# A change to a kernel

A Trainium2 kernel in raw Bass. Each change is traced through the code before it is run; then its result is given, and at the end why.

## The inputs

From the reference program:

~~~python
D_MODEL = 1024
BATCH = 1
SEQ = 256
DEPTH = 1
CONV_WIDTH = 512
CONV_KERNEL = 31
N_HEADS = 8
QK_NOPE_DIM = 64
QK_ROPE_DIM = 32
V_HEAD_DIM = 64
Q_LORA_RANK = 384
KV_LORA_RANK = 256
ROPE_THETA = 10000.0
Q_BLOCK = 128
QK_HEAD_DIM = QK_NOPE_DIM + QK_ROPE_DIM
MLA_WIDTH = N_HEADS * V_HEAD_DIM
D_FF = 2816
FFN_KERNEL = 3
N_BRANCHES = 2
NORM_EPS = 1e-6
IN_SPLITS = (2 * CONV_WIDTH, Q_LORA_RANK, KV_LORA_RANK, QK_ROPE_DIM, N_BRANCHES * D_MODEL)
D_IN = 2 * CONV_WIDTH + Q_LORA_RANK + KV_LORA_RANK + QK_ROPE_DIM + N_BRANCHES * D_MODEL
DEPTH_2 = 2
CHUNK = 64
RMS_EPS = 1e-6
POOL_WINDOWS = (2, 4, 8, 16)
N_POOL_GROUPS = len(POOL_WINDOWS)
POOL_WIDTH = D_MODEL // 2
POOL_GROUP = POOL_WIDTH // N_POOL_GROUPS
CONV_CH = D_MODEL // 2
CONV_K = 3
MIX_IN0 = POOL_WIDTH + 3 * CONV_CH
HEAD_DIM = 64
N_Q_HEADS = D_MODEL // HEAD_DIM
N_KV_HEADS = 2
Q_PER_KV = N_Q_HEADS // N_KV_HEADS
WINDOW = 128
WINDOW_CHUNKS = -(-WINDOW // CHUNK)
N_BUCKETS = 32
MAX_DISTANCE = 128
def setup_inputs(seed=0):
    out = dict(first_inputs(seed))
    for name, value in second_inputs(seed + 1).items():
        if name != "x":
            out[name + "_2"] = value
    return out
def setup_inputs(seed=0):
    import zlib
    import numpy as np
    out = dict(_drawn_inputs(seed))
    spreads = {}
    factors = {'conv_ln_b': 2.702,
     'q_norm_g': 8.0,
     'kv_norm_g': 3.246,
     'ev_norm_ffn_2': 3.09,
     'od_norm_mix_2': 3.952,
     'od_sinks_2': 64.0,
     'od_b_o_2': 10.242,
     'od_norm_ffn_2': 2.67,
     'final_norm_2': 23.222,
     'od_b_qkv_2': 3.76}
    for name, (base, spread) in spreads.items():
        noise = np.random.default_rng([zlib.crc32(name.encode()), seed]).standard_normal(out[name].shape)
        drawn = base * np.exp(spread * noise) if base else spread * noise
        out[name] = __import__('jax').numpy.asarray(drawn.astype(out[name].dtype))
    for name, factor in factors.items():
        out[name] = (out[name] * factor).astype(out[name].dtype)
    return out
~~~

## The kernel

This version passes the check below. Parts that the changes do not touch are left out, as marked.

~~~python
import concourse.bass as bass
from concourse import mybir
from contextlib import ExitStack
import numpy as np
P = 128
T = 256
D = 1024
KD = D // P
CW = 512
TAPS = 31
PADC = TAPS // 2
QR, KVR = 384, 256
# ... lines 13 to 15 left out
NH2 = 16
# ... lines 17 to 26 left out
class Plan:
# ... lines 28 to 36 left out
    def put(self, width, matrix, row, cols):
        if self.used + width > GW:
            self.fresh()
        off = self.used
        self.fill[-1].append((off, width, matrix, row, cols))
        self.used += width
        return len(self.fill) - 1, off
    def tile(self, matrix, ktiles, cols, whole=True):
        if whole and self.used + P * ktiles > GW:
            self.fresh()
        self.jobs.append([(*self.put(P, matrix, k * P, cols), k) for k in range(ktiles)])
def spread(first, count, before=0, after=0):
    return [-1] * before + list(range(first, first + count)) + [-1] * after
def make_plan():
# ... lines 51 to 115 left out
    at["mix"] = len(p.jobs)
# ... lines 117 to 130 left out
    at["k2"] = len(p.jobs)
    for kv in range(2):
        p.tile("od_w_qkv_2", KD, spread(1024 + kv * 64, 64) * 2)
    at["v2"] = len(p.jobs)
    p.tile("od_w_qkv_2", KD, spread(1152, P))
    at["q2"] = len(p.jobs)
# ... lines 137 to 142 left out
AT = PLAN.at
# ... lines 144 to 166 left out
def release_points():
    out, closed = {}, 0
    for n, mine, ends_job, ends_granule in PIECES:
        if ends_granule and not ends_job:
            closed += 1
        if ends_granule:
            out[mine[0][0]] = ("job", n + 1) if ends_job else ("granule", closed)
# ... lines 174 to 186 left out
PARAMS = [("norm1_g", 8), ("conv_dw_w", 4 * TAPS), ("conv_dw_b", 4), ("conv_ln_g", 4), ("conv_ln_b", 4),
          ("b_conv_out", 8), ("q_norm_g", 3), ("kv_norm_g", 2), ("norm2_g", 8), ("ffn_dw_w", 3 * 2 * NF),
          ("ffn_dw_b", 2 * NF), ("norm_f_g", 8), ("ev_norm_mix_2", 8), ("ev_pool_scale_2", 4),
          ("ev_conv_w_2", 12), ("ev_norm_ffn_2", 8), ("od_norm_mix_2", 8), ("bq", 8), ("bk", 2), ("bv", 1),
# ... lines 191 to 213 left out
def program(nc, wall, x_d, params_d, consts_d, pos_d, onehot_d, relb_d, poolw_d, recip_d, fgain_d,
            mgain_d, scratch, rows_in, rows_out, out_d):
    f32, f32r, i32 = mybir.dt.float32, mybir.dt.float32r, mybir.dt.int32
    ACT, ALU, AX = mybir.ActivationFunctionType, mybir.AluOpType, mybir.AxisListType
    MUL, ADD, SUB, MAX = ALU.mult, ALU.add, ALU.subtract, ALU.max
    ctx = ExitStack()
    with ctx:
# ... lines 221 to 228 left out
        def sem(name):
            return ctx.enter_context(nc.semaphore(name))
# ... lines 231 to 234 left out
        ah = place("ah", [P, KD, T], f32r)
        al = place("al", [P, KD, T], f32r)
# ... lines 237 to 240 left out
        rstd = place("rstd", [P, T], f32)
        rlat = place("rlat", [P, T], f32)
        rsq = place("rsq", [P, T], f32)
        ssum = place("ssum", [P, T], f32)
        var = place("var", [P, T], f32)
# ... lines 246 to 250 left out
        nsk = place("nsk", [P, NH2], f32)
# ... lines 252 to 293 left out
        relb = place("relb", [32, NH2], f32, 13 * KB + 768)
        ttab = place("ttab", [NH2, 384], f32, 14 * KB)
        pre = place("pre", [P, 2, T], f32, 0)
        z = place("z", [P, 4, T + 2], f32, 2 * KB)
        zc = place("zc", [P, 4, T], f32, 6 * KB + 128)
# ... lines 299 to 304 left out
        KX = 384
        oh2 = place("oh2", [P, KD, T], f32r, 0)
        ol2 = place("ol2", [P, KD, T], f32r, 8 * KB)
        btab = place("btab", [P, NH2, KX], f32, 24 * KB)
        q2 = place("q2", [P, KD, T], f32, 48 * KB)
        k2 = place("k2", [P, 4, T], f32, 56 * KB)
        v2 = place("v2", [P, 2, 512], f32, 60 * KB)
        kk = place("kk", [P, 3, T], f32, 64 * KB)
        s2 = place("s2", [P, 2, 2, KX], f32, 64 * KB)
        p2T = place("p2T", [P, 2, 2, KX], f32, 16 * KB)
# ... lines 315 to 351 left out
        before = con[:, CC["before"]:CC["before"] + P]
        first_row = con[:, CC["first_row"]:CC["first_row"] + 2 * NE]
        rows0 = mgain[:, D:D + P]
        def pcol(name, i):
            return par[:, COL[name] + i:COL[name] + i + 1]
# ... lines 357 to 368 left out
        var2_done, rsq_done, rstd_sqrt = sem("var2_done"), sem("rsq_done"), sem("rstd_sqrt")
# ... lines 370 to 380 left out
        gate_sig, glu_done, gates_sig = sem("gate_sig"), sem("glu_done"), sem("gates_sig")
        conv_step, xc_done, xn_done = sem("conv_step"), sem("xc_done"), sem("xn_done")
        ang_ready, rope_sin, rope_ready = sem("ang_ready"), sem("rope_sin"), sem("rope_ready")
        ang_step = sem("ang_step")
        s_done, neg_done, exp_done, prob_done = sem("s_done"), sem("neg_done"), sem("exp_done"), sem("prob_done")
        max_done = sem("max_done")
        keys_zeroed, key_biased, query_biased = sem("keys_zeroed"), sem("key_biased"), sem("query_biased")
        value_biased = sem("value_biased")
        tr_done, pt_done, pv_done = sem("tr_done"), sem("pt_done"), sem("pv_done")
        x_new, biased, pads_set = sem("x_new"), sem("biased"), sem("pads_set")
        pre_done, z_done, u_copied = sem("pre_done"), sem("z_done"), sem("u_copied")
        pooled_done, pool_mm, yb_done = sem("pooled_done"), sem("pool_mm"), sem("yb_done")
# ... lines 393 to 398 stand in the diff
        rank_done, slot_mm, flag_ready, idx_ready = sem("rank_done"), sem("slot_mm"), sem("flag_ready"), sem("idx_ready")
        sel_ready = sem("sel_ready")
        zeros_set, rows_zeroed, dispatched = sem("zeros_set"), sem("rows_zeroed"), sem("dispatched")
        xg_loaded, xgt_mm, xg_hi, xg_lo = sem("xg_loaded"), sem("xgt_mm"), sem("xg_hi"), sem("xg_lo")
        gu_done, parts_used = sem("gu_done"), sem("parts_used")
        silu_done, prod_done = sem("silu_done"), sem("prod_done")
        t_done, at_hi, at_lo = sem("t_done"), sem("at_hi"), sem("at_lo")
        y_out, y_stored, y_last = sem("y_out"), sem("y_stored"), sem("y_last")
        row_back = [sem(f"row_back{i}") for i in range(4)]
        gains_loaded, added = sem("gains_loaded"), sem("added")
        fin_sq, fin_var, fin_std = sem("fin_sq"), sem("fin_var"), sem("fin_std")
        fin_rstd, fin_out, stored = sem("fin_rstd"), sem("fin_out"), sem("stored")
# ... lines 411 to 413 left out
        def wait_drained(eng, n):
            if n in TAKEN:
                eng.wait_ge(x_new, TAKEN[n])
            else:
                eng.wait_ge(drained[n % 4], ON_BANK[n])
        def jb(n):
            return bank[n % 4][:, 0:T]
        def wait_release(eng, g):
            kind, count = RELEASE[g]
            eng.wait_ge(jobs_done if kind == "job" else granules_used, count)
        @block.sync
        def _(sp):
# ... lines 426 to 438 left out
            def load_expert(E, back):
                for j in range(2, BODY + 2):
                    g = GD + j
                    if j == 12:
                        sp.wait_ge(y_out, E * 2 + 2)
                        sp.dma_start(rows_out[bass.ds(E * P, P), :], ysb[:]).then_inc(y_stored, 16)
                    if j == 20:
                        sp.wait_ge(dispatched, 64)
                        sp.wait_ge(xgt_mm, E * 2 + 2)
                        sp.dma_start(xgt[:], rows_in[bass.ds(E * P + 2 * P, P), :]).then_inc(xg_loaded, 16)
                    sp.wait_ge(lo_done, E * BODY + (GS + j - NW + 1))
                    sp.dma_start(wraw[:, g % NW, :],
                                 wall[bass.ds(E * BODY + (g - back * BODY), 1), :, :].rearrange("g p n -> (g p) n")
# ... lines 452 to 469 left out
        def _(pool):
            pool.memset(ones[:], 1.0).then_inc(ones_set, 1)
            steps = [0]
            def add(dst, a, b, done):
                nc.gpsimd.tensor_tensor(dst, a, b, ADD).then_inc(done, 1)
            def sum_squares(first):
                for c in range(1, KD):
                    pool.wait_ge(sq_done, first + c + 1)
                    if c == 1:
                        if steps[0]:
                            pool.wait_ge(stat_done, STAT_OF[first])
# ... lines 481 to 497 left out
            angle(po.tensor_scalar(a1, a0, float(1 / (2 * np.pi)), MAGIC, MUL, ADD))
# ... lines 499 to 503 left out
            for part in (c1, c2, c3):
                angle(po.tensor_scalar(a2, a1, -part, None, MUL))
                angle(po.tensor_tensor(a0, a2, a0, ADD))
# ... lines 507 to 511 left out
            po.tensor_scalar(a2, a2, -1.0, float(np.pi / 2), MUL, ADD).then_inc(ang_ready, 1)
# ... lines 513 to 540 left out
            pool.dma_start(scratch.rearrange("q h r -> h q r"),
                           ttab[:].rearrange("h (a r) -> h a r", a=1).broadcast_to([NH2, P, 384])
                           ).then_inc(table_rep, 16)
            for c in range(KD):
# ... lines 545 to 553 left out
                if c == 0:
                    nc.gpsimd.tensor_copy(rlat[:], sq2[:, 0, :]).then_inc(summed2, 1)
                else:
                    pool.wait_ge(summed2, c)
                    add(rlat[:], rlat[:], sq2[:, c % 2, :], summed2)
# ... lines 559 to 562 left out
            pool.memset(pb_[:, 0:16], 0.0).then_inc(edges_set, 1)
            pool.wait_ge(late, 32)
            pool.wait_ge(edges_set, 1)
# ... lines 566 to 570 left out
            for q in range(4):
                i = 3 - q
                pool.wait_ge(u_copied, q + 1)
                src, dst = pu[:, i, :], pa
                for step in range(i + 1):
                    sh = 1 << step
                    window(nc.gpsimd.tensor_tensor(dst[:, 16:PP], src[:, 16:PP], src[:, 16 - sh:PP - sh], ADD))
                    src, dst = dst, (pb_ if dst is pa else pa)
                window(nc.gpsimd.tensor_tensor(dst[:, 16:PP], src[:, 16:PP], recip[:, i, :], MUL))
                nc.gpsimd.tensor_tensor(pooled[:, i, :], dst[:, 16:PP], pu[:, i, 16:PP], SUB).then_inc(pooled_done, 1)
                pool.wait_ge(pooled_done, q + 1)
            for name in ("h4", "od"):
                sum_squares(SQ[name])
            pool.wait_ge(table_rep, 16)
# ... lines 585 to 598 stand in the diff
            pool.wait_ge(idx_ready, 1)
            for t in range(2):
                pool.wait_ge(h_rows, t + 1)
                for r in range(2):
                    i = 2 * t + r
                    pool.indirect_dma_start(out=rows_in, out_offset=bass.IndirectOffsetOnAxis(ap=idx[:, i:i + 1], axis=0),
                                            in_=htm[:, t, :], in_offset=None).then_inc(dispatched, 16)
            pool.wait_ge(dispatched, 64)
            pool.wait_ge(y_last, 16)
            for t in range(2):
                for r, dst in enumerate((yrow1, yrow2)):
                    i = 2 * t + r
                    pool.indirect_dma_start(out=dst[:, t, :], out_offset=None, in_=rows_out,
                                            in_offset=bass.IndirectOffsetOnAxis(ap=idx[:, i:i + 1], axis=0)
                                            ).then_inc(row_back[i], 16)
        @block.tensor
        def _(pe):
# ... lines 616 to 625 left out
            def piece(i, xh, xl, ready=None, moving=None):
# ... lines 627 to 630 left out
                for g, off, k in tiles:
# ... lines 632 to 639 left out
                    else:
                        t = slice(moving * P, moving * P + P)
# ... lines 642 to 645 left out
                elif ends_granule:
                    mm.then_inc(granules_used, 1)
            at_piece = [0]
            def job(n, xh, xl, ready=None, moving=None):
                while at_piece[0] < len(PIECES) and PIECES[at_piece[0]][0] == n:
                    piece(at_piece[0], xh, xl, ready, moving)
                    at_piece[0] += 1
# ... lines 653 to 694 left out
            def squares(n, first):
                sums([sq[:, c, :] for c in range(n)], lambda c: (sq_done, first + c + 1))
# ... lines 697 to 699 left out
            first = lambda k: (h_lo, k + 1)
# ... lines 701 to 703 left out
            for n in range(2, AT["latent"] + 5):
                job(n, ah, al, first)
            pe.wait_ge(con_loaded, 32)
            for n in range(5, 7):
                job(AT["latent"] + n, ah, al)
            squares(3, SQ["q"])
            job(GJ[0], ah, al)
            squares_kv = [sq[:, 3 + c, :] for c in range(2)]
            sums(squares_kv, lambda c: (sq_done, SQ["kv"] + c + 1))
            for j in range(1, 5):
                job(GJ[j], ah, al)
# ... lines 715 to 761 left out
            for i in range(KD):
                job(AT["mla_out"] + i, oh, ol, lambda k: (o_lo, k + 1))
            for i in range(KD):
                job(AT["conv_out"] + i, lnh, lnl, lambda k: (ln_lo, k + 1))
            for i in range(KD):
                job(AT["w_out"] + i, mh, ml, lambda k: (m_lo, k + 1))
            job_pair(AT["up1"], ah, al, lambda k: (h_lo, KD + k + 1))
            summed_squares(2)
            for i in range(2, 2 * NF):
                job(AT["up1"] + i, ah, al)
            pe.wait_ge(table_loaded, 32)
            nc.tensor.matmul(bank[6][0:NH2, 0:384], relb[:, :], onehot[:, :], start=True, stop=True).then_inc(table_mm, 1)
            for i in range(KD):
                job(AT["down1"] + i, fh, fl, lambda k: (f_lo, k + 1))
            job_pair(AT["mix"], ah, al, lambda k: (h_lo, 2 * KD + k + 1))
# ... lines 777 to 780 left out
            nc.tensor.matmul(bank[7][:, T:2 * T], ones[:], rlat[:], start=True, stop=True).then_inc(stat_done, 1)
            stat[0] += 1
            for i in range(2, 8):
                job(AT["mix"] + i, ah, al)
# ... lines 785 to 792 left out
            for q in range(4):
                job(AT["mix"] + 8 + 2 * q, ah, al)
                if q >= 2:
                    pool_mix(q - 2)
                job(AT["mix"] + 9 + 2 * q, ah, al)
# ... lines 798 to 821 left out
            for i in range(2, KD):
                job(AT["mix_out"] + i, mh, ml)
            job_pair(AT["up2"], ah, al, lambda k: (h_lo, 3 * KD + k + 1))
            summed_squares(4)
            for i in range(2, 2 * NF):
                job(AT["up2"] + i, ah, al)
            for i in range(KD):
                job(AT["down2"] + i, fh, fl, lambda k: (f_lo, NF + k + 1))
            job_pair(AT["k2"], ah, al, lambda k: (h_lo, 4 * KD + k + 1))
            summed_squares(5)
            for i in range(2, 2):
                job(AT["k2"] + i, ah, al)
            job(AT["v2"], ah, al)
# ... lines 835 to 839 left out
            def scores2(p):
                wait_drained(pe, AT["q2"] + p)
                pe.wait_ge(query_biased, p + 1)
                if p:
                    pe.wait_ge(biased, p)
                for a in range(2):
                    kk = k2[:, 2 * (p // 4) + a, :]
                    nc.tensor.matmul(bank[4 + a][:, 0:P], q2[:, p, 0:P], kk[:, 0:P], start=True, stop=True)
                    mm = nc.tensor.matmul(bank[4 + a][:, P:KX], q2[:, p, P:T], kk, start=True, stop=True)
                mm.then_inc(s_done, 1)
# ... lines 850 to 855 left out
            def weigh2(p):
                pe.wait_ge(pt_done, NH1 + 2 * p + 2)
                pe.wait_ge(o_lo, 4 + p)
                vs = [v2[:, kt, (2 * (p // 4) + a) * P:(2 * (p // 4) + a + 1) * P] for a in range(2) for kt in range(2)]
# ... lines 860 to 862 left out
                for a in range(2):
                    nc.tensor.matmul(bank[7][:, P:T], vs[2 * a], pt[:, a, P:T], start=(a == 0), stop=False)
                    mm = nc.tensor.matmul(bank[7][:, P:T], vs[2 * a + 1], pt[:, a, T:KX], start=False, stop=(a == 1))
                mm.then_inc(pv_done, 1)
            def output(i, k0, k1):
                n = AT["w_o"] + i
                if k0 == 0:
                    wait_drained(pe, n - 4)
                for g, off, k in PLAN.jobs[n][k0:k1]:
                    once(lo_done, TURN[g] + 1)
                    once(o_lo, 4 + k + 1)
                    s = TURN[g] % NS
                    mm = three(jb(n), whi[:, s, off:off + P], wlo[:, s, off:off + P], oh2[:, k, :], ol2[:, k, :],
                               k == 0, k == KD - 1)
# ... lines 877 to 897 stand in the diff
                    output(0, 4, 6); output(1, 4, 6)
            weigh2(KD - 1)
            output(2, 5, 6); output(3, 5, 6)
            for i in range(4):
                output(i, 6, KD)
            def by_token(k):
                pe.wait_ge(x_new, TAKEN[AT["w_o"] + k])
                for t in range(2):
                    mm = nc.tensor.matmul(bank[6 + t][:, 0:NE], xres[:, k, t * P:(t + 1) * P], rgain[:, k, :],
                                          start=(k == 0), stop=(k == KD - 1))
                if k == KD - 1:
                    mm.then_inc(logit_mm, 1)
# ... lines 910 to 915 left out
            for i in range(KD):
                if i >= 4:
                    job(AT["w_o"] + i, oh2, ol2, lambda k: (o_lo, 4 + k + 1))
# ... lines 919 to 945 left out
            def expert(E):
                def part(j, out, c, half, last):
                    s = (GS + j) % NS
                    pe.wait_ge(lo_done, E * BODY + (GS + j + 1))
                    for i in range(4):
                        k = 4 * half + i
                        w = slice(i * 512, (i + 1) * 512)
# ... lines 953 to 959 left out
                def down(j, c, half):
# ... lines 961 to 965 left out
                    for i in range(2):
                        k = 2 * half + i
                        for n in range(2):
                            w = slice(i * D + n * 512, i * D + (n + 1) * 512)
# ... lines 970 to 974 left out
                for j, (kind, c, half) in enumerate(MOE):
                    if kind == "G":
                        if half == 0 and c >= 2:
                            pe.wait_ge(silu_done, E * FC + (c - 1))
                        part(j, bank[c % 2], c, half, half == 1)
                    elif kind == "U":
# ... lines 981 to 984 left out
                        part(j, bank[2 + c % 2], c, half, half == 1)
# ... lines 986 to 1003 left out
        def _(act):
# ... lines 1005 to 1018 left out
            def std():
# ... lines 1020 to 1022 left out
                sc.activation(var[:], var[:], ACT.Sqrt).then_inc(std_done, 1)
            def operand_chunk(c, gain):
                sc.activation(ah[:, c, :], xres[:, c, :], ACT.Copy, scale=gain).then_inc(h_hi, 1)
# ... lines 1026 to 1028 left out
            def split_past(n):
                split_to(last_granule(n) + (RELEASE[last_granule(n)] == ("job", n + 1)))
            act.wait_ge(x_loaded, 16)
            act.wait_ge(par_loaded, 16)
            for c in range(KD):
                operand_chunk(c, pcol("norm1_g", c))
            split_to(-1)
            std()
            for i in range(4):
                split_past(2 * i + 1)
# ... lines 1039 to 1044 left out
            for c in range(5):
                n = AT["latent"] + c
                split_past(n)
# ... lines 1048 to 1053 left out
            def gate(j):
                if j < 5:
                    split_past(GJ[j])
# ... lines 1057 to 1077 left out
            for t in range(2):
# ... lines 1079 to 1081 left out
                src = bank[n % 4].rearrange("p (h c) -> p h c", h=4)
                dst = vpad1[:, t, :].rearrange("p (h c) -> p h c", h=4)
                sc.activation(dst[:, :, 0:64], src[:, :, 0:64], ACT.Copy)
                sc.activation(dst[:, :, 192:256], src[:, :, 64:128], ACT.Copy).then_inc(drained[n % 4], 1)
# ... lines 1086 to 1100 left out
            for c in range(4):
                act.wait_ge(xn_done, c + 1)
                sc.activation(acc[:, c, :], acc[:, c, :], ACT.Silu, bias=pcol("conv_ln_b", c),
                              scale=pcol("conv_ln_g", c)).then_inc(ln_silu, 1)
# ... lines 1105 to 1117 left out
            def take(phase, gain, second=None):
                for i in range(KD):
                    if i < KD - 1:
                        split_past(AT[phase] + i)
# ... lines 1122 to 1126 left out
                    if second is not None:
                        if i >= 2:
                            act.wait_ge(summed2, i - 1)
                        sc.activation(sq2[:, i % 2, :], xres[:, i, :], ACT.Square, scale=pcol(second, i)).then_inc(sq2_done, 1)
                split_past(AT[phase] + KD - 1)
            take("w_out", lambda c: pcol("norm2_g", c))
            std()
            act.wait_ge(pads_set, 1)
            for i in range(NF + 2):
                if i < NF:
                    n = AT["up1"] + 2 * i
                    split_past(n + 1)
                    for a in range(2):
# ... lines 1140 to 1142 left out
                        sc.activation(facc[:, i % 2, a, :], fpad[:, i % 2, a, 1:T + 1], ACT.Identity,
                                      scale=pcol("ffn_dw_w", (NF * 2) + a * NF + i),
                                      bias=pcol("ffn_dw_b", a * NF + i)).then_inc(f_tap, 1)
                        sc.activation(fside[:, i % 2, a, :], fpad[:, i % 2, a, 0:T], ACT.Copy,
                                      scale=pcol("ffn_dw_w", a * NF + i)).then_inc(f_side, 1)
# ... lines 1148 to 1154 left out
            sc.activation(ttab[:, :], bank[6][0:NH2, 0:384], ACT.Copy).then_inc(table_out, 1)
            take("down1", lambda c: gfg[:, c:c + 1], "norm_f_g")
            act.wait_ge(rsq_done, 1)
            sc.activation(rstd[:], rsq[:], ACT.Sqrt).then_inc(rstd_sqrt, 1)
            act.wait_ge(var2_done, 1)
            sc.activation(var[:], var[:], ACT.Sqrt).then_inc(rstd_sqrt, 1)
            for i in range(4):
                split_to(last_granule(AT["mix"] + 2 * i))
            def pool_hi(q):
                i = 3 - q
                act.wait_ge(pool_mm, q + 1)
                sc.activation(mh[:, i, :], bank[4 + q][:, 0:T], ACT.Copy,
                              scale=pcol("ev_pool_scale_2", i)).then_inc(p_hi, 1)
            for q in range(4):
                split_to(last_granule(AT["mix"] + 8 + 2 * q))
# ... lines 1170 to 1175 left out
            take("mix_out", lambda c: pcol("ev_norm_ffn_2", c))
            std()
            for i in range(NF):
                n = AT["up2"] + 2 * i
                split_past(n + 1)
# ... lines 1181 to 1185 left out
            act.wait_ge(f_prod, 2 * NF)
            sc.activation(fh[:, NF - 1, :], fprod[:, (NF - 1) % 2, :], ACT.Copy).then_inc(f_hi, 1)
            take("down2", lambda c: pcol("od_norm_mix_2", c))
            std()
            sc.activation(rlat[:, 0:1], ident[:, 0:1], ACT.Exp)
            act.wait_ge(keys_zeroed, 1)
            for kv in range(2):
                n = AT["k2"] + kv
                split_past(n)
                wait_drained(act, n)
                for a in range(2):
                    h = slice(64 * a, 64 * a + 64)
# ... lines 1198 to 1211 stand in the diff
                    for t, w in enumerate((slice(0, P), slice(P, KX))):
                        i = 4 + 2 * a + t
                        sc.activation(s2[:, p % 2, a, w], s2[:, p % 2, a, w], ACT.Exp, bias=st[:, p % 2, i:i + 1],
                                      accum_out=st[:, p % 2, 4 + i:5 + i]).then_inc(exp_done, 1)
                sc.activation(st[:, p % 2, 12:16], st[:, p % 2, 12:16], ACT.Exp).then_inc(exp_done, 1)
            def turned2(p, a):
                act.wait_ge(tr_done, NH1 + 2 * p + a + 1)
                if p >= 2:
                    act.wait_ge(pv_done, 4 + p - 1)
                sc.activation(p2T[:, p % 2, a, :], bank[6][:, 0:KX], ACT.Copy).then_inc(pt_done, 1)
# ... lines 1222 to 1229 stand in the diff
                turned2(p, 0)
                if p:
                    weighed2(p - 1)
                turned2(p, 1)
                if p + 1 < KD:
                    softmax2(p + 1)
                if p + 2 < KD:
                    query(p + 2)
            weighed2(KD - 1)
            for i in range(KD):
                split_to(last_granule(AT["w_o"] + i))
            def split_ahead(g):
# ... lines 1242 to 1331 left out
        def _(v):
# ... lines 1333 to 1337 left out
            def link(ins):
                ins.then_inc(vstep, 1)
                chain[0] += 1
                v.wait_ge(vstep, chain[0])
# ... lines 1342 to 1353 left out
            def split_past(n):
                split_to(last_granule(n) + (RELEASE[last_granule(n)] == ("job", n + 1)))
            def inverse_std(width, dst):
# ... lines 1357 to 1360 left out
                link(ve.tensor_scalar(var[:], bank[7][:, 0:T], 1.0 / width, EPS, MUL, ADD))
# ... lines 1362 to 1364 left out
                link(ve.reciprocal(dst[:], var[:]))
            def normalise(n, dst, src, gain, first, scale, done):
                for c in range(n):
                    ve.scalar_tensor_tensor(dst(c), src(c), pcol(gain, first + c), scale[:], MUL, MUL).then_inc(done, 1)
            low_chunks = [0]
            def operand_low(c, gain):
                low_chunks[0] += 1
                v.wait_ge(h_hi, low_chunks[0])
                ve.scalar_tensor_tensor(al[:, c, :], xres[:, c, :], gain(c), ah[:, c, :].bitcast(f32), MUL, SUB
# ... lines 1374 to 1380 left out
            for c in range(KD):
                ve.tensor_scalar(xg1[:, c, :], xres[:, c, :], pcol("norm1_g", c), None, MUL).then_inc(xg1_done, 1)
            for c in range(KD):
                operand_low(c, lambda c: pcol("norm1_g", c))
# ... lines 1385 to 1387 left out
            link(ve.tensor_scalar(nsk[:], par[:, COL["sinks"]:COL["sinks"] + NH2], -1.0, None, MUL))
# ... lines 1389 to 1392 left out
            inverse_std(D, rstd)
            conv_at = [0]
            def conv(count):
                for _ in range(count):
# ... lines 1397 to 1401 left out
                    tap, c = rest // 2, 2 * pair + rest % 2
                    if tap == 0:
                        v.wait_ge(glu_done, c + 1)
                        ve.tensor_scalar(acc[:, c, :], u[:, c, 0:T], pcol("conv_dw_w", c), pcol("conv_dw_b", c),
                                         MUL, ADD).then_inc(conv_step, 1)
                    else:
                        v.wait_ge(conv_step, m - 1)
                        ve.scalar_tensor_tensor(acc[:, c, :], u[:, c, tap:tap + T], pcol("conv_dw_w", 4 * tap + c),
                                                acc[:, c, :], MUL, ADD).then_inc(conv_step, 1)
            def drain(n, dst, scale=None):
                wait_job(v, n)
                ve.tensor_tensor(dst, jb(n), (rstd if scale is None else scale)[:], MUL).then_inc(drained[n % 4], 1)
            for i in range(4):
# ... lines 1415 to 1420 left out
                split_past(2 * i + 1)
                conv(5 if i == 1 else 8 if i > 1 else 0)
            for c in range(5):
# ... lines 1424 to 1426 left out
                split_past(n)
                conv(2)
            v.wait_ge(rope_ready, 1)
            link(ve.tensor_tensor(cosb[:], cosb[:], rstd[:], MUL))
            link(ve.tensor_tensor(sinb[:], sinb[:], rstd[:], MUL))
# ... lines 1432 to 1437 left out
            link(ve.tensor_tensor(kr[:], kr[:], sinb[:], ADD))
            split_to(last_granule(AT["latent"] + 6))
            inverse_std(QR, rlat)
            normalise(3, lambda c: lat[:, c, :], lambda c: lat[:, c, :], "q_norm_g", 0, rlat, lat_normed)
            split_to(last_granule(GJ[0]))
            def gate(j):
# ... lines 1444 to 1446 left out
                split_past(GJ[j])
            def head_in(h):
# ... lines 1449 to 1453 left out
                ve.tensor_tensor(khd[:, h % 3, :], jb(HJ[h] + 1), kr[:], ADD).then_inc(drained[(HJ[h] + 1) % 4], 1)
# ... lines 1455 to 1461 left out
            def probabilities(h):
                v.wait_ge(exp_done, 2 * h + 2)
                s_ = st[:, h % 2, :]
                link(ve.reciprocal(s_[:, 8:10], s_[:, 4:6]))
# ... lines 1466 to 1472 left out
            inverse_std(KVR, rlat)
            normalise(2, lambda c: lat[:, 3 + c, :], lambda c: lat[:, 3 + c, :], "kv_norm_g", 0, rlat, lat_normed)
# ... lines 1475 to 1493 left out
            for c in range(4):
                ve.scalar_tensor_tensor(acc[:, c, :], bank[7][:, 0:T], -1.0 / CW, acc[:, c, :], MUL, ADD
# ... lines 1496 to 1501 left out
            inverse_std(CW, rlat)
            for c in range(4):
                v.wait_ge(sq_done, SQ["ln"] + c + 1)
                ve.tensor_tensor(acc[:, c, :], acc[:, c, :], rlat[:], MUL).then_inc(xn_done, 1)
# ... lines 1506 to 1516 left out
            for i in range(KD):
# ... lines 1518 to 1521 left out
                ve.scalar_tensor_tensor(gates[:, i, :], jb(n), pcol("b_conv_out", i), gates[:, i, :], ADD, MUL
# ... lines 1523 to 1525 left out
                ve.tensor_tensor(gates[:, i, :], gates[:, i, :], gates[:, 8 + i, :], ADD).then_inc(m_sum, 1)
# ... lines 1527 to 1531 left out
            def residual(phase, gain=None, bias=None, ahead=None):
                for i in range(KD):
# ... lines 1534 to 1538 left out
                    if bias is None:
                        ve.tensor_tensor(xres[:, i, :], jb(n), xres[:, i, :], ADD).then_inc(x_new, 1)
                    else:
                        ve.scalar_tensor_tensor(xres[:, i, :], jb(n), pcol(bias, i), xres[:, i, :], ADD, ADD
# ... lines 1543 to 1547 left out
                    if i < KD - 1:
                        split_past(n)
                if gain is not None:
                    operand_low(KD - 1, gain)
                split_past(AT[phase] + KD - 1)
            residual("w_out", lambda c: pcol("norm2_g", c))
            link(ve.memset(fpad[:], 0.0))
            v.sem_inc(pads_set, 1)
            inverse_std(D, rstd)
# ... lines 1557 to 1559 left out
            for i in range(NF + 3):
# ... lines 1561 to 1571 left out
                if 1 <= i <= NF:
                    for a in range(2):
                        v.wait_ge(f_pool, 2 * i - 1 + a)
                        ve.scalar_tensor_tensor(facc[:, (i - 1) % 2, a, :], fpad[:, (i - 1) % 2, a, 2:2 + T],
                                                pcol("ffn_dw_w", 4 * NF + a * NF + i - 1), facc[:, (i - 1) % 2, a, :],
                                                MUL, ADD).then_inc(f_acc, 1)
                if i >= 3:
                    ffn_low(i - 3, 0)
                if i < NF:
                    split_past(n + 1)
            residual("down1", lambda c: gfg[:, c:c + 1])
            split_to(last_granule(AT["mix"]))
            stats_read[0] += 1
            v.wait_ge(stat_done, stats_read[0])
            link(ve.tensor_scalar(var[:], bank[7][:, 0:T], EPS / D, EPS * EPS, MUL, ADD))
            link(ve.scalar_tensor_tensor(rsq[:], bank[7][:, T:2 * T], 1.0 / D, var[:], MUL, ADD))
            ve.reciprocal(rsq[:], rsq[:]).then_inc(rsq_done, 1)
            v.wait_ge(rsq_done, 1)
            def normalise_two(i):
                for c in (2 * i, 2 * i + 1):
                    ve.scalar_tensor_tensor(xres[:, c, :], xres[:, c, :], pcol("norm_f_g", c), rlat[:], MUL, MUL
                                            ).then_inc(norm_done, 1)
            def mid_norm():
# ... lines 1595 to 1600 stand in the diff
                n = AT["mix"] + 2 * i
                split_to(last_granule(n))
                drain(n, pre[:, i % 2, :], rsq)
# ... lines 1604 to 1621 stand in the diff
            def pool_low(q):
                i = 3 - q
                v.wait_ge(p_hi, q + 1)
                ve.scalar_tensor_tensor(ml[:, i, :], bank[4 + q][:, 0:T],
                                        pcol("ev_pool_scale_2", i), mh[:, i, :].bitcast(f32), MUL, SUB).then_inc(p_lo, 1)
            for q in range(4):
                n = AT["mix"] + 8 + 2 * q
                i = 3 - q
                wait_job(v, n)
                ve.tensor_tensor(pu[:, i, 16:PP], jb(n), rstd[:], MUL).then_inc(u_copied, 1)
                v.wait_ge(u_copied, q + 1)
# ... lines 1633 to 1638 stand in the diff
                wait_job(v, n + 1)
# ... lines 1640 to 1645 stand in the diff
            normalise_two(0)
            residual("mix_out", lambda c: pcol("ev_norm_ffn_2", c), ahead=normalise_two)
            inverse_std(D, rstd)
            for i in range(NF):
                n = AT["up2"] + 2 * i
                split_to(last_granule(n))
                if i >= 2:
                    v.wait_ge(f_prod, NF + i - 1)
                drain(n, fact[:, i % 2, :])
                drain(n + 1, fup[:, i % 2, :])
                if i:
                    ffn_low(i - 1, NF)
                split_past(n + 1)
                wait_drained(v, n + 1)
                v.wait_ge(f_act, NF + i + 1)
                v.wait_ge(f_lo, NF + max(i - 1, 0))
                ve.tensor_tensor(fprod[:, i % 2, :], fup[:, i % 2, :], fact[:, i % 2, :], MUL).then_inc(f_prod, 1)
            ffn_low(NF - 1, NF)
            residual("down2", lambda c: pcol("od_norm_mix_2", c))
            inverse_std(D, rstd)
            for i in range(3):
                n = AT["k2"] + i
                split_to(last_granule(n))
                drain(n, kk[:, i, :])
                if i == 1:
# ... lines 1671 to 1677 stand in the diff
                for a in range(2):
                    dst = v2[:, :, :].rearrange("p t (kv c) -> p t kv c", kv=2)[:, :, :, 192 * a:192 * a + 64]
                    ve.tensor_copy(dst, bank[7][:, 0:T].rearrange("p (t kv j) -> p t kv j", t=2, kv=2))
            def before_exp(p):
                s_ = st[:, p % 2, :]
                v.wait_ge(s_done, NH1 + p + 1)
                if p >= 2:
                    v.wait_ge(tr_done, NH1 + 2 * p - 2)
                ve.scalar_tensor_tensor(s2[:, p % 2, :, :], psum[:, 4:6, 0:KX], SCALE2, btab[:, 2 * p:2 * p + 2, :], MUL, ADD
                                        ).then_inc(biased, 1)
                v.wait_ge(biased, p + 1)
                pair = s_[:, 0:4].rearrange("p (a t) -> p a t", a=2)
                ve.tensor_reduce(pair[:, :, 0], s2[:, p % 2, :, 0:P], AX.X, MAX)
                link(ve.tensor_reduce(pair[:, :, 1], s2[:, p % 2, :, P:KX], AX.X, MAX))
# ... lines 1692 to 1696 left out
                ve.tensor_tensor(s_[:, 12:16].rearrange("p (a t) -> p a t", a=2), sinks, neg, ADD).then_inc(neg_done, 1)
            def after_exp(p):
                s_ = st[:, p % 2, :]
                v.wait_ge(exp_done, 2 * NH1 + 5 * p + 5)
                link(ve.tensor_tensor(s_[:, 8:12], s_[:, 8:12], s_[:, 12:16], ADD))
                link(ve.reciprocal(s_[:, 0:4], s_[:, 8:12]))
                ins = None
                for a in range(2):
                    for t, w in enumerate((slice(0, P), slice(P, KX))):
                        i = 2 * a + t
                        ins = ve.tensor_scalar(s2[:, p % 2, a, w], s2[:, p % 2, a, w], s_[:, i:i + 1], None, MUL)
                ins.then_inc(prob_done, 1)
            def weighed2(p):
                v.wait_ge(o_hi, 4 + p + 1)
                lo(ol2[:, p, :], bank[7][:, 0:T], oh2[:, p, :]).then_inc(o_lo, 1)
            def query(p):
                drain(AT["q2"] + p, q2[:, p, :])
            def split_half(half):
                i = g_at[0]
                w = slice(half * GW // 2, (half + 1) * GW // 2)
                if half == 0:
                    v.wait_ge(hi_done, i + 1)
                    lo(wlo[:, i % NS, w], wraw[:, SPLITS[i] % NW, w], whi[:, i % NS, w])
# ... lines 1720 to 1733 stand in the diff
                    weighed2(p - 1)
                if p + 2 < KD:
                    query(p + 2)
                if 1 <= p <= 6:
                    split_half((p - 1) % 2)
                if p + 1 < KD:
                    after_exp(p + 1)
            weighed2(KD - 1)
            def split_ahead(g):
                m = GD + g
                i = GS + g
                v.wait_ge(hi_done, i + 1)
                lo(wlo[:, i % NS, :], wraw[:, m % NW, :], whi[:, i % NS, :]).then_inc(lo_done, 1)
            for i in range(KD):
                n = AT["w_o"] + i
                split_to(last_granule(n))
                wait_job(v, n)
                ve.scalar_tensor_tensor(xres[:, i, :], jb(n), pcol("od_b_o_2", i), xres[:, i, :], ADD, ADD
                                        ).then_inc(x_new, 1)
                if i < KD - 1:
                    split_past(n)
# ... lines 1755 to 1764 left out
            link(ve.tensor_tensor(cmp1[:], cmp1[:], cmp2[:], ADD))
            link(ve.tensor_reduce(rank[:], cmp1[:], AX.X, ADD))
# ... lines 1767 to 1769 left out
            link(ve.tensor_tensor(rs[:, 12:14], rs[:, 8:10], rs[:, 10:12], ADD))
            ve.tensor_scalar(rs[:, 12:14], rs[:, 12:14], 1.0 / D, EPS, MUL, ADD).then_inc(tok_var, 1)
# ... lines 1772 to 1774 left out
            link(ve.tensor_tensor(row[:], counts, first_row.rearrange("p (t e) -> p t e", t=2), ADD))
            link(ve.tensor_tensor(row[:], row[:], spill[:], ADD))
            link(ve.tensor_tensor(row[:], row[:], selm[:], MUL))
            ve.tensor_reduce(rsum[:], row[:], AX.X, ADD)
# ... lines 1779 to 1785 left out
            link(ve.reciprocal(rtm[:], rs[:, 12:14]))
# ... lines 1787 to 1803 left out
            link(ve.tensor_reduce(rs[:, 4:6], ex[:], AX.X, ADD))
            link(ve.reciprocal(rs[:, 6:8], rs[:, 4:6]))
            link(ve.tensor_tensor(comb[:], ex[:], rs[:, 6:8].rearrange("p (t a) -> p t a", a=1).broadcast_to([P, 2, NE]), MUL))
            for r in range(2):
                link(ve.tensor_tensor(ex[:], row[:], rr[:, :, r:r + 1].broadcast_to([P, 2, NE]), ALU.is_equal))
                link(ve.tensor_tensor(ex[:], ex[:], comb[:], MUL))
                link(ve.tensor_reduce(wrow[:, 2 * r:2 * r + 2], ex[:], AX.X, ADD))
            def inputs_lo(E):
                for half, b in ((0, 7), (1, 1)):
                    v.wait_ge(xg_hi, E * 2 + (half + 1))
                    w = slice(4 * half, 4 * half + 4)
# ... lines 1815 to 1849 left out
            for t in range(2):
                for r, src in enumerate((yrow1, yrow2)):
# ... lines 1852 to 1854 left out
                    ve.scalar_tensor_tensor(xtm[:, t, :], src[:, t, :], wrow[:, 2 * r + t:2 * r + t + 1], xtm[:, t, :],
                                            MUL, ADD).then_inc(added, 1)
            v.wait_ge(fin_sq, 2)
            ve.tensor_scalar(rs[:, 10:12], rs[:, 8:10], 1.0 / D, EPS, MUL, ADD).then_inc(fin_var, 1)
            v.wait_ge(fin_std, 1)
            ve.reciprocal(rs[:, 14:16], rs[:, 12:14]).then_inc(fin_rstd, 1)
# ... lines 1861 to 1865 left out
def pack_weights(w):
    wall = np.zeros((GD + NE * BODY + 2, P, GW), np.float32)
    for g, fill in enumerate(PLAN.fill):
        for off, width, name, row, cols in fill:
            cols = np.asarray(cols)
            ok = np.nonzero(cols >= 0)[0]
            wall[g][:, off + ok] = w[name][row:row + P][:, cols[ok]]
# ... lines 1873 to 1887 left out
def pack_params(a):
# ... lines 1889 to 1895 left out
    parts["sinks"] = np.broadcast_to(a["od_sinks_2"][0][None, :], (P, NH2))
# ... lines 1897 to 1919 left out
def kernel(**inputs):
# ... lines 1921 to 1942 left out
    scratch = nc.dram_tensor("bias_rows", (P, NH2, 384), mybir.dt.float32, kind="Internal").ap()
# ... lines 1944 to 1946 left out
    program(nc, *args, scratch, rows_in, rows_out, out)
    r = _run(nc, [arrays], core_ids=[0])
    return np.asarray(r.results[0]["out_0"]).reshape(1, T, D)
~~~

## The check

Each version is built for the chip and then run in the instruction-level simulator with its race detector on. The run must end, and the outputs must be finite and agree with the reference within bounds. A version can fail by a data race, a semaphore race, a deadlock, NaN or inf, wrong values, a read of memory that it has not written, or a refusal by the build. The simulator fills memory that was never written with NaN and refuses most reads of bytes that still belong to an earlier tile.

## Change 1, to the kernel above

~~~diff
--- before.py
+++ after.py
@@ -393,6 +393,7 @@
         y_hi, y_lo, p_hi, p_lo = sem("y_hi"), sem("y_lo"), sem("p_hi"), sem("p_lo")
         edges_set, window_step = sem("edges_set"), sem("window_step")
         table_mm, table_out, table_rep, bias_ready = sem("table_mm"), sem("table_out"), sem("table_rep"), sem("bias_ready")
+        bias_rest = sem("bias_rest")
         xtm_mm, xtm_out, xtm_sq = sem("xtm_mm"), sem("xtm_out"), sem("xtm_sq")
         tok_var, tok_std, h_rows = sem("tok_var"), sem("tok_std"), sem("h_rows")
         logit_mm, routed_max, routed_exp = sem("logit_mm"), sem("routed_max"), sem("routed_exp")
@@ -585,14 +586,17 @@
             wait_job(pool, AT["k2"] - 1)
             skew = NH2 * 384 - 1
             low, high = slice(0, 64), slice(64, P)
-            for part, first, cols, src in ((low, 0, slice(128, 320), 127), (high, 64, slice(192, KX), 127 + 64),
-                                           (low, 0, slice(0, 64), 255), (high, 64, slice(0, 128), 255)):
-                width = cols.stop - cols.start
-                pool.dma_start(btab[part, :, cols],
-                               bass.AP(scratch.tensor, first * skew + src, [[skew, 64], [384, NH2], [1, width]])
-                               ).then_inc(bias_ready, 16)
-            pool.memset(k2[:], 0.0).then_inc(keys_zeroed, 1)
-            pool.memset(v2[:], 0.0).then_inc(keys_zeroed, 1)
+            for first_head in (0, NH2 // 2):
+                for part, first, cols, src in ((low, 0, slice(128, 320), 127), (high, 64, slice(192, KX), 127 + 64),
+                                               (low, 0, slice(0, 64), 255), (high, 64, slice(0, 128), 255)):
+                    width = cols.stop - cols.start
+                    pool.dma_start(btab[part, first_head:first_head + NH2 // 2, cols],
+                                   bass.AP(scratch.tensor, first * skew + src + first_head * 384,
+                                           [[skew, 64], [384, NH2 // 2], [1, width]])
+                                   ).then_inc(bias_rest if first_head else bias_ready, 16)
+                if first_head == 0:
+                    pool.memset(k2[:], 0.0).then_inc(keys_zeroed, 1)
+                    pool.memset(v2[:], 0.0).then_inc(keys_zeroed, 1)
             pool.wait_ge(x_new, TAKEN[AT["w_o"]])
             pool.dma_start(mgain[:], mgain_d).then_inc(gains_loaded, 16)
             pool.dma_start(fgain[:], fgain_d).then_inc(gains_loaded, 16)
@@ -877,21 +881,26 @@
                 if k1 == KD:
                     mm.then_inc(jobs_done, 1)
                     at_piece[0] += 1
-            for p in range(3):
+            for p in range(2):
                 job(AT["q2"] + p, ah, al)
             turn_values()
             scores2(0)
+            job(AT["q2"] + 2, ah, al)
+            scores2(1)
+            job(AT["q2"] + 3, ah, al)
             for p in range(KD):
-                if p + 1 < KD:
+                if 0 < p < KD - 1:
                     scores2(p + 1)
                 flip2(p, 0)
                 if p:
                     weigh2(p - 1)
                 flip2(p, 1)
-                if p + 3 < KD:
-                    job(AT["q2"] + p + 3, ah, al)
+                if p + 4 < KD:
+                    job(AT["q2"] + p + 4, ah, al)
+                elif p == KD - 4:
+                    output(0, 0, 3); output(1, 0, 3)
                 elif p == KD - 3:
-                    output(0, 0, 4); output(1, 0, 4)
+                    output(0, 3, 4); output(1, 3, 4)
                 elif p == KD - 2:
                     output(2, 0, 5); output(3, 0, 5)
                 else:
@@ -1198,14 +1207,14 @@
                     sc.activation(k2[h, 2 * kv + a, :], kk[h, kv, :], ACT.Identity,
                                   bias=par[h, COL["bk"] + kv:COL["bk"] + kv + 1]).then_inc(key_biased, 1)
             n = AT["v2"]
-            split_past(n)
             wait_drained(act, n)
             sc.activation(kk[:, 2, :], kk[:, 2, :], ACT.Identity, bias=pcol("bv", 0)).then_inc(value_biased, 1)
             def query(p):
                 n = AT["q2"] + p
                 wait_drained(act, n)
                 sc.activation(q2[:, p, :], q2[:, p, :], ACT.Identity, bias=pcol("bq", p)).then_inc(query_biased, 1)
-                split_past(n)
+                if p:
+                    split_past(n)
             def softmax2(p):
                 act.wait_ge(neg_done, NH1 + p + 1)
                 for a in range(2):
@@ -1222,8 +1231,9 @@
             def weighed2(p):
                 act.wait_ge(pv_done, 4 + p + 1)
                 sc.activation(oh2[:, p, :], bank[7][:, 0:T], ACT.Copy).then_inc(o_hi, 1)
+            query(0)
+            split_past(AT["v2"])
             split_past(AT["q2"])
-            query(0)
             query(1)
             softmax2(0)
             for p in range(KD):
@@ -1595,6 +1605,17 @@
                 ve.tensor_scalar(var[:], bank[7][:, 0:T], 1.0 / D, EPS, MUL, ADD).then_inc(var2_done, 1)
                 v.wait_ge(var2_done, 1)
                 v.sem_inc(stat_read, 1)
+            def mixer_conv(i):
+                wait_drained(v, AT["mix"] + 2 * i + 1)
+                if i == 0:
+                    v.wait_ge(edges_set, 1)
+                link(ve.tensor_scalar(zc[:, i, :], z[:, i, 0:T], pcol("ev_conv_w_2", i), None, MUL))
+                for tap in (1, 2):
+                    link(ve.scalar_tensor_tensor(zc[:, i, :], z[:, i, tap:tap + T], pcol("ev_conv_w_2", 4 * tap + i),
+                                                 zc[:, i, :], MUL, ADD))
+                if i == 0:
+                    v.wait_ge(rstd_sqrt, 1)
+                link(ve.tensor_tensor(zc[:, i, :], zc[:, i, :], rstd[:], MUL))
             for i in range(4):
                 if i == 1:
                     mid_norm()
@@ -1604,18 +1625,8 @@
                 wait_job(v, n + 1)
                 wait_drained(v, n)
                 ve.tensor_tensor(z[:, i, 2:T + 2], jb(n + 1), pre[:, i % 2, :], MUL).then_inc(drained[(n + 1) % 4], 1)
-                wait_drained(v, n + 1)
-                if i == 0:
-                    v.wait_ge(edges_set, 1)
-                link(ve.tensor_scalar(zc[:, i, :], z[:, i, 0:T], pcol("ev_conv_w_2", i), None, MUL))
-                for tap in (1, 2):
-                    link(ve.scalar_tensor_tensor(zc[:, i, :], z[:, i, tap:tap + T], pcol("ev_conv_w_2", 4 * tap + i),
-                                                 zc[:, i, :], MUL, ADD))
-                if i == 0:
-                    v.wait_ge(rstd_sqrt, 1)
-                link(ve.tensor_tensor(zc[:, i, :], zc[:, i, :], rstd[:], MUL))
-            v.wait_ge(rstd_sqrt, 2)
-            link(ve.reciprocal(rlat[:], var[:]))
+                if i:
+                    mixer_conv(i - 1)
             def gated_low(q):
                 v.wait_ge(y_hi, q + 1)
                 lo(ml[:, 7 - q, :], yb[:, q % 2, :], mh[:, 7 - q, :]).then_inc(y_lo, 1)
@@ -1633,6 +1644,8 @@
                 v.sem_inc(drained[n % 4], 1)
                 if q:
                     gated_low(q - 1)
+                else:
+                    mixer_conv(3)
                 split_to(last_granule(n))
                 if q >= 2:
                     pool_low(q - 2)
@@ -1640,6 +1653,9 @@
                 ve.tensor_tensor(yb[:, q % 2, :], jb(n + 1), zc[:, i, :], MUL).then_inc(yb_done, 1)
                 v.wait_ge(yb_done, q + 1)
                 v.sem_inc(drained[(n + 1) % 4], 1)
+                if q == 1:
+                    v.wait_ge(rstd_sqrt, 2)
+                    link(ve.reciprocal(rlat[:], var[:]))
             gated_low(3)
             pool_low(2)
             pool_low(3)
@@ -1671,7 +1687,8 @@
                     ve.memset(btab[0:64, :, 320:KX], -1e30)
                     ve.memset(btab[64:128, :, 128:192], -1e30)
                     ve.memset(btab[0:64, :, 64:128], -1e30)
-                split_past(n)
+                if i < 2:
+                    split_past(n)
             def values():
                 v.wait_ge(keys_zeroed, 2)
                 v.wait_ge(values_turned, 1)
@@ -1720,14 +1737,17 @@
                 else:
                     lo(wlo[:, i % NS, w], wraw[:, SPLITS[i] % NW, w], whi[:, i % NS, w]).then_inc(lo_done, 1)
                     g_at[0] += 1
-            split_past(AT["q2"])
             query(0)
+            split_past(AT["v2"])
             query(1)
             values()
             v.wait_ge(bias_ready, 64)
             before_exp(0)
+            split_past(AT["q2"])
             after_exp(0)
             for p in range(KD):
+                if p == 3:
+                    v.wait_ge(bias_rest, 64)
                 if p + 1 < KD:
                     before_exp(p + 1)
                 if p:
~~~

### Trace

1. Hunks in order.
- A new semaphore `bias_rest`.
- Pool: the four skewed loads of `btab` become eight, heads 0..7 on `bias_ready` and heads 8..15 on `bias_rest`. The memsets of `k2` and `v2` stand between the groups.
- PE: `q2` jobs 2 and 3 and `scores2(1)` move around the loop head, later jobs run one trip earlier, and `output(0/1)` splits into 0..3 and 3..4.
- Act: `split_past(AT["v2"])` moves after `query(0)`, and `split_past(AT["q2"])` follows it.
- Vector, mixer: the conv on `z`/`zc` becomes `mixer_conv`, run one chunk late. Chunk 3 runs inside q=0, and the reciprocal into `rlat` moves to the end of q=1.
- Vector, attention: no `split_past` after the v2 drain, `split_past(AT["q2"])` after `before_exp(0)`, and a wait on `bias_rest` at p=3.

2. Bias address. `scratch` is (P, 16, 384), so head h adds 384h. The source offset adds `first_head * 384`, that is 0 or 3072, with `[384, 8]` for the heads. The destination `btab[part, 0:8 or 8:16, cols]` has 64 × 8 × width elements, the same as the source. Partitions come from dim 0 only, as the Trainium skill's DMA page demands. Columns: the low half gets 128:320 and 0:64 by DMA, with 320:384 and 64:128 by memset. The high half gets 192:384 and 0:128 by DMA, with 128:192 by memset. There is full cover and no overlap.

3. Bias waits. Each semaphore receives 4 × 16 = 64, and both waits ask for 64, the full sum, so no partial completion can satisfy them. `before_exp(p)` reads heads 2p and 2p+1. Pairs 0..3 read heads 0..7, after `bias_ready`. At loop p=3 the wait on `bias_rest` comes before `before_exp(4)`, which reads heads 8 and 9. Pool waits for nothing between the two groups, so the 64 arrives. Closed by `if p == 3: v.wait_ge(bias_rest, 64)`.

4. Does `k2` or `v2` get cleared after being filled? Both memsets still increment `keys_zeroed`. Act waits 1 before writing `k2`, and `values()` waits 2 before writing `v2`. Closed.

5. PE order by hand. Before the loop: q2_0, q2_1, `turn_values`, scores 0, q2_2, scores 1, q2_3. Loop p=0: no scores, then q2_4. p=1: scores 2, q2_5. p=3: scores 4, q2_7. p=4: scores 5, outputs k 0..2. p=5: scores 6, outputs k=3. p=6: scores 7, outputs 2 and 3. p=7: no scores. Every pair is scored once (0, 1, 2..7) and every q2 job is issued once.

6. Banks 4 and 5. `scores2(1)` waits `biased` ≥ 1, which `before_exp(0)` gives after reading both banks. `before_exp(0)` needs `s_done` from scores 0, already issued, the `bias_ready` loads, and `values_turned`, also issued earlier. There is no cycle with q2_2 between them, provided its weights are split.

7. Job banks. Job n reuses the bank of n-4. q2_3 follows v2, drained before `query(0)`. q2_4 at p=0 follows q2_0, and q2_5 follows q2_1, both drained before the loop. q2_6 at p=2 follows q2_2, drained at vector p=0. q2_7 at p=3 follows q2_3, drained at vector p=1. `output(0, 0, 3)` waits for q2_4 (vector p=2) and `output(1, 0, 3)` for q2_5 (vector p=3). None needs PE to be further on.

8. Output accumulation. k=0 starts the group, and k=3 arrives in a separate call with start false. Between them no job is issued on either bank: scores use 4 and 5, flips 6, values 7. k=2 needs `o_lo` 7, from `weighed2(2)` at vector p=3, whose `weigh2(2)` is issued at PE p=3. k=3 needs 8, from vector p=4, with `weigh2(3)` issued at PE p=4. Closed by `once(o_lo, 4 + k + 1)`.

9. Can the earlier jobs wait for weights that vector splits only later? `split_to`, `NS` and `NW` are left out. Each q2 or w_o job is 1024 columns. Expert slices reach 4 × 512 = 2048, so a granule holds at least two jobs. Vector's half splits complete only at p=2, 4 and 6. The earlier order wanted w_o 1 at PE p=5, and vector p=6 cannot finish before PE p=6 because of `weighed2(5)`. That weight was therefore ready by vector p=4. Now it is wanted at PE p=4. Vector p=4 before its half split needs scores 5 and `weigh2(3)`, both issued earlier in PE trip 4, and q2_6. It is met late at worst.

10. The same test for q2. With granules B=(v2,q2_0), C=(q2_1,q2_2), D=(q2_3,q2_4), E=(q2_5,q2_6), F=(q2_7,w_o0), G=(w_o1,w_o2), step 9 implies three slots or more. Before the loop vector then covers B+3=E. F comes at vector p=2, and PE wants it at p=3. With pairs (q2_0,q2_1), (2,3), (4,5), (6,7), the granule of q2_6 is completed at vector p=2. That needs only scores 3, `weigh2(1)` and q2_4, all ahead of q2_6 in PE's stream. No deadlock in either alignment.

11. Moved splits. Vector's `split_past(AT["q2"])` needs act's `hi_done`. Act runs `query(0)`, then both splits, and `query(0)` needs only vector's drain of q2_0, which precedes vector's own split. q2_1 and q2_2 lie in granules covered by `split_past` of the k2 jobs. q2_3 may need the late split, which follows `before_exp(0)`, and that depends, in PE's stream, only on scores 0 and work ahead of it. Act does not need the late vector split before `softmax2(0)`: it is at most about one granule ahead. Closed as far as the printed lines go.

12. `kk` and `s2` both start at 64 KB. `before_exp(0)` writes `s2`, and `values()` has waited for `values_turned` before that. Act read the key rows before the value bias. Unchanged and ordered.

13. Mixer. At i=1..3 `mixer_conv(i-1)` reads `z[:, i-1]`, complete through `wait_drained` on job 2(i-1)+1. Each conv step is linked, as same-engine reads after writes need. `rstd` is first read at i=1 after `rstd_sqrt` ≥ 1. Act gives that from `rsq_done`, issued before the loop. `mid_norm` at i=1 writes `var`, not `rstd`. Closed.

14. Chunk 3. At q=0 the first user of `zc[:, 3]` is `yb`, with i = 3-q = 3, and `mixer_conv(3)` precedes it. `pu[:, 3]` uses `rstd` after the waits made in earlier convs. Closed by the `else: mixer_conv(3)` branch.

15. New lifetime: `z[:, 3]` is still read after `u_copied`, while Pool begins on `pa`, `pb_` and `pooled`. Places of `pu`, `pa` and `pooled` are left out. `pb_`'s border is cleared before the pooling loop, which suggests storage apart from `z`; for `pooled` no printed line decides.

16. `rlat` now comes at the end of q=1, with `var` untouched since `mid_norm` and `rstd_sqrt` ≥ 2 waited. Its first reader is `normalise_two(0)`, after q=3, and the reciprocal is linked. Closed.

17. Weighing. No fault is found. The riskiest access is the read of `btab` heads 8 and up, closed by the `bias_rest` wait. What remains is the unseen placement behind step 15 and the unseen split bookkeeping. The forecast is a pass.

Verdict before the run: it passes the check (chance of passing: 82 in 100).

### Result

The version passed the check. It also gave the right result on a Trainium2 chip.

## Why change 1 passed

A near version failed with a semaphore race:

~~~text
SemaphoreRace: DVE (I-12651) waits for semaphore $197 bias_ready >= 64, which can be met by Pool (I-1578) (incremented it to 16), Pool (I-1579) (incremented it to 32), Pool (I-1580) (incremented it to 48), Pool (I-1581) (incremented it to 64) and also by Pool (I-1584) (incremented it to 80), Pool (I-1585) (incremented it to 96), Pool (I-1586) (incremented it to 112), Pool (I-1587) (incremented it to 128): on hardware the wait may pass after either.
~~~

From that version to this one:

~~~diff
--- before.py
+++ after.py
@@ -394,4 +394,5 @@
         edges_set, window_step = sem("edges_set"), sem("window_step")
         table_mm, table_out, table_rep, bias_ready = sem("table_mm"), sem("table_out"), sem("table_rep"), sem("bias_ready")
+        bias_rest = sem("bias_rest")
         xtm_mm, xtm_out, xtm_sq = sem("xtm_mm"), sem("xtm_out"), sem("xtm_sq")
         tok_var, tok_std, h_rows = sem("tok_var"), sem("tok_std"), sem("h_rows")
@@ -592,5 +593,6 @@
                     pool.dma_start(btab[part, first_head:first_head + NH2 // 2, cols],
                                    bass.AP(scratch.tensor, first * skew + src + first_head * 384,
-                                           [[skew, 64], [384, NH2 // 2], [1, width]])).then_inc(bias_ready, 16)
+                                           [[skew, 64], [384, NH2 // 2], [1, width]])
+                                   ).then_inc(bias_rest if first_head else bias_ready, 16)
                 if first_head == 0:
                     pool.memset(k2[:], 0.0).then_inc(keys_zeroed, 1)
@@ -1746,5 +1748,5 @@
             for p in range(KD):
                 if p == 3:
-                    v.wait_ge(bias_ready, 128)
+                    v.wait_ge(bias_rest, 64)
                 if p + 1 < KD:
                     before_exp(p + 1)
@@ -1753,6 +1755,6 @@
                 if p + 2 < KD:
                     query(p + 2)
-                if p <= 5:
-                    split_half(p % 2)
+                if 1 <= p <= 6:
+                    split_half((p - 1) % 2)
                 if p + 1 < KD:
                     after_exp(p + 1)
~~~

The riskiest edit is the split load of `btab`. Pool issues four DMAs for heads 0 to 7, two memsets, then four DMAs for heads 8 to 15. No printed wait stands between the groups, so all eight may be in flight when Vector reaches `v.wait_ge(bias_ready, 64)`.

The line that keeps this right is `.then_inc(bias_rest if first_head else bias_ready, 16)`. Each semaphore gets 4 × 16 = 64 in all, so each wait for 64 needs every load of its own group. `before_exp(0)` to `before_exp(3)` read heads 0 to 7. `v.wait_ge(bias_rest, 64)` at p=3 precedes `before_exp(4)`, which reads heads 8 and 9.

The near version put all eight loads on `bias_ready` and waited for 64, then for 128. Its message lists I-1578 to I-1581 raising the count to 64, and I-1584 to I-1587 raising it to 128, as increments that can meet the wait for 64. The repair also moves the `split_half` calls one trip later; those lines touch neither `bias_ready` nor `bias_rest`, so they do not bear on this message. The rule against this comes from the message. The Trainium skill's page "DMA: Bandwidth & Descriptors" gives the chip's reason: a DMA's 16 arrives as separate engine completions, so a later DMA's share can fill the count of one that has not landed. The stale read of `btab` this allows on a chip was not run for the near version.

The trace in hindsight. The forecast was right. Step 3 decided it: four loads of 16 on each semaphore, both waits at the full sum of 64, and `bias_rest` waited before `before_exp(4)`. It gives the rule that the near version broke. One detail in step 16 is loose: `var` is not untouched after `mid_norm`, since Act takes its square root in place. The wait for `rstd_sqrt` ≥ 2 orders that write before the reciprocal, so the step's conclusion stands. Steps 9 to 11 rest on assumed granule packing and slot counts, with `split_to`, `NS` and `NW` left out. Step 15 rests on the unprinted places of `pu`, `pa` and `pooled`. The result settles that this version neither deadlocks nor races there in the checked run; it does not show which assumed packing is the real one.

To carry over. When one group of DMA loads is split so that a consumer can start on the first part, check that the early wait's count can be reached only by that part's loads. Later loads in flight, with nothing to order them behind the first part's completion or behind the early wait, must not raise that wait's semaphore; here they got their own.
